# A change to a kernel

A Trainium2 kernel in Tile. Each change is traced through the code before it is run; then its result is given, and at the end why.

## The inputs

From the reference program:

~~~python
D_MODEL = 1024
BATCH = 1
SEQ = 256
DEPTH = 2
N_MIXERS = 2
N_HEADS = 16
HEAD_DIM = D_MODEL // N_HEADS
BLOCK_Q = 128
POOL_WINDOWS = (2, 4, 8, 16)
N_POOL_GROUPS = len(POOL_WINDOWS)
POOL_GROUP = D_MODEL // N_POOL_GROUPS
D_FF = 2816
PLE_DIM = 256
EPS = 1e-6
CHUNK = 64
Q_BLOCK = 128
ROPE_THETA = 10000.0
LN_EPS = 1e-5
RMS_EPS = 1e-6
DN_ALPHA = (2 * DEPTH) ** 0.25
DN_BETA = (8 * DEPTH) ** -0.25
N_MLA = (DEPTH + 1) // 2
N_DSA = DEPTH // 2
MLA_HEADS = 8
MLA_NOPE = 128
MLA_ROPE = 64
MLA_V = 128
MLA_Q_RANK = 384
MLA_KV_RANK = 256
MLA_IN = MLA_Q_RANK + MLA_KV_RANK + MLA_ROPE
DSA_HEADS = 8
DSA_HEAD_DIM = D_MODEL // DSA_HEADS
IDX_HEADS = 8
IDX_DIM = 64
DSA_TOPK_MAX = 256
DSA_HD = DSA_HEADS * DSA_HEAD_DIM
DSA_IN = 3 * DSA_HD + IDX_HEADS * IDX_DIM + IDX_DIM + IDX_HEADS
PEER_HEADS = 8
PEER_NKEYS = 128
PEER_EXPERTS = PEER_NKEYS * PEER_NKEYS
PEER_QDIM = 256
PEER_TOPK = 16
PEER_TOK_BLOCK = 128
_drawn_inputs = setup_inputs
def setup_inputs(seed=0):
    out = dict(first_inputs(seed))
    for name, value in second_inputs(seed + 1).items():
        if name != "x":
            out[name + "_2"] = value
    return out
def setup_inputs(seed=0):
    import zlib
    import numpy as np
    out = dict(_drawn_inputs(seed))
    spreads = {}
    factors = {'q_norm': 3.008,
     'k_norm': 3.19,
     'norm_ple': 3.528,
     'mla_q_norm_2': 8.0,
     'mla_kv_norm_2': 8.0}
    for name, (base, spread) in spreads.items():
        noise = np.random.default_rng([zlib.crc32(name.encode()), seed]).standard_normal(out[name].shape)
        drawn = base * np.exp(spread * noise) if base else spread * noise
        out[name] = __import__('jax').numpy.asarray(drawn.astype(out[name].dtype))
    for name, factor in factors.items():
        out[name] = (out[name] * factor).astype(out[name].dtype)
    return out
~~~

## The kernel

This version passes the check below. Parts that the changes do not touch are left out, as marked.

~~~python
from contextlib import ExitStack
import concourse.bass as bass
import concourse.tile as tile
from concourse import mybir
F32 = mybir.dt.float32
F32R = mybir.dt.float32r
U32 = mybir.dt.uint32
AF = mybir.ActivationFunctionType
ALU = mybir.AluOpType
AX = mybir.AxisListType
PSUM = bass.MemoryType.PSUM
S = 256
NT = 2
D = 1024
KD = D // 128
DFF = 2816
PLE = 256
EPS = 1e-6
LN_EPS = 1e-5
ALPHA = 4 ** 0.25
NEG = -1e30
NKEYS = 128
NEXP = NKEYS * NKEYS
TOPK = 16
PH = 8
WCOLS = 1024
NBLK = 28
PQ_AHEAD = 9
UP_LAG = 17
DVE_UNITS = 0
# ... lines 31 to 37 stand in the diff
OWN = ("tei", "tg", "hg", "isc", "msk", "mx", "kr", "wi")
C_ID = 0
C_TRI = 128
C_ONE = 256
C_SBM = 384
C_CHM = 768
C_IOTA = 1152
C_HALF = C_IOTA + 16
C_END = C_HALF + 2
C_POOL0 = C_END
C_POOL1 = C_POOL0 + 4 * 256
C_ALL = C_POOL1 + 4 * 128
R_END = 2 * (32 + 64)
def _consts():
    import numpy as np
    c = np.zeros((128, C_ALL), np.float32)
    i = np.arange(128)
    c[:, C_ID:C_ID + 128] = np.eye(128)
    c[:, C_TRI:C_TRI + 128] = i[:, None] >= i[None, :]
    c[:, C_ONE:C_ONE + 128] = 1.0
    m = np.zeros((128, 384), np.float32)
    m[:, :128] = np.where(i[:, None] < i[None, :], 0.0, NEG)
    m[:, 256:] = m[:, :128]
    c[:, C_SBM:C_SBM + 384] = m
    q = np.arange(256) // 64
    m = np.zeros((128, 384), np.float32)
    m[:, :128] = np.where(q[None, :128] <= q[:128, None], 0.0, NEG)
    m[:, 128:] = np.where(q[None, :] <= q[128:, None], 0.0, NEG)
    c[:, C_CHM:C_CHM + 384] = m
    t = np.arange(256)
    for g, w in enumerate((2, 4, 8, 16)):
        cnt = np.minimum(t + 1, w).astype(np.float32)
        d = t[None, :] - t[:, None]
        b = np.where((d >= 0) & (d < w), np.float32(1.0) / cnt[None, :], np.float32(0.0))
        b = (b - np.eye(256, dtype=np.float32)).astype(np.float32)
        c[:, C_POOL0 + 256 * g:C_POOL0 + 256 * g + 256] = b[:128]
        c[:, C_POOL1 + 128 * g:C_POOL1 + 128 * g + 128] = b[128:, 128:]
    c[:, C_IOTA:C_IOTA + 16] = np.arange(16)
    c[:, C_HALF] = -0.5
    r = []
    for dim in (64, 128):
        inv = np.power(np.float32(10000.0), -np.arange(0, dim, 2, dtype=np.float32) / np.float32(dim)).astype(np.float32)
        ang = (np.arange(S, dtype=np.float32)[:, None] * inv[None, :]).astype(np.float32)
        r += [np.cos(ang), np.sin(ang)]
    return c, np.concatenate(r, axis=1).astype(np.float32)
class Kernel:
    def __init__(self, ctx, tc, args, cst, rope, out):
        self.tc, self.nc, self.a, self.out = tc, tc.nc, args, out
        nc = self.nc
        pool = lambda n, b=1, **k: ctx.enter_context(tc.tile_pool(name=n, bufs=b, **k))
        self.cp = pool("cst")
        self.bp = pool("blk")
        self.wp = pool("wgt")
        self.sp = pool("sml", 3)
        self.pp = pool("psm", 6, space=PSUM)
        self.tp = pool("pst", 2, space=PSUM)
        ctx.enter_context(tc.manual_schedule())
        self.free_blk = list(range(NBLK))
        self.count = 0
        c = self.cp.tile([128, C_END], F32, name="consts")
        self.c, self.cst = c, cst
        self.ident = c[:, C_ID:C_ID + 128]
        self.mhalf = c[:, C_HALF:C_HALF + 1]
        self.x = [self.blk([128, D]) for _ in range(NT)]
        self.gcol = {}
        self.gc = self.cp.tile([128, 16 + 55 + 64], F32, name="gcols")
        rows = [self.blk([16, 128]), self.blk([55, 128]), self.blk([64, 128])]
        ln = lambda n: args[n].rearrange("l (k p) -> (l k) p", p=128)
        nc.sync.dma_start(rows[0].ap, ln("norm_ffn1"))
        nc.sync.dma_start(c[:, :128], cst[:, :128])
        self.plan_all()
        for i in range(2):
            for t in range(NT):
                nc.sync.dma_start(self.x[t].ap[:, 512 * i:512 * i + 512],
                                  args["x"][0, t * 128:(t + 1) * 128, 512 * i:512 * i + 512])
            self.w_load(1)
        for l in range(2):
# ... lines 115 to 137 left out
        def cols(i, c0, n):
            ps = self.pst()
            nc.tensor.transpose(ps[:, :n], rows[i].ap, self.ident[:n, :n])
            nc.vector.tensor_copy(self.gc[:, c0:c0 + n], ps[:, :n])
# ... lines 142 to 144 left out
        self.defer(8, lambda: cols(1, 16, 55))
        self.defer(9, lambda: cols(2, 71, 64))
    class Blk:
        pass
    def blk(self, shape, dt=F32):
        b = Kernel.Blk()
        b.i = self.free_blk.pop(0)
# ... lines 152 to 177 left out
    def plan_all(self):
# ... lines 179 to 183 left out
        n0 = 0
# ... lines 185 to 213 left out
        self.raw, self.hl, self.hl_blk = {}, {}, {}
        self.pre = {}
        self.n_load = self.n_split = self.n_take = self.n_done = 0
# ... lines 217 to 223 left out
        for n0, nw in blocks:
# ... lines 225 to 247 left out
            t = self.wp.tile([128, kn, nw], F32, name=f"wr{i}", tag="raw", bufs=RAW_BUFS)
# ... lines 249 to 251 left out
    def w_ahead(self, upto, blocks=False):
        nc = self.nc
        upto = min(upto, len(self.plan))
        while self.n_split < upto:
            i = self.n_split
            self.w_load()
            if i >= self.n_load:
                return
            _, kn, nw, split = self.plan[i]
            if split:
                if blocks:
                    self.hl_blk[i] = [self.blk([128, kn, nw], F32R) for _ in range(2)]
                    h, l = (b.ap for b in self.hl_blk[i])
                else:
                    h = self.wp.tile([128, kn, nw], F32R, name=f"wh{i}", tag="wh", bufs=HL_BUFS)
                    l = self.wp.tile([128, kn, nw], F32R, name=f"wl{i}", tag="wl", bufs=HL_BUFS)
                r = self.raw.pop(i)
                nc.scalar.activation(h, r, AF.Copy)
                nc.vector.tensor_tensor(l, r, h.bitcast(F32), ALU.subtract)
                self.hl[i] = (h, l)
            self.n_split += 1
            self.w_mark()
        self.w_load()
# ... lines 275 to 279 left out
    def w_take(self, i):
        assert i == self.n_take
        self.w_ahead(min(i + HL_BUFS - 1, max(i + 1, self.w_cap)))
        self.n_take += 1
        return self.hl.pop(i)
    def w_drop(self, i):
        self.free(self.hl_blk.pop(i, []))
# ... lines 287 to 289 left out
    def w_give_raw(self, i):
        del self.raw[i]
        self.n_take = i + 1
        self.w_mark()
        self.w_load()
    def defer(self, steps, fn):
        self.dq.append([steps, fn])
# ... lines 297 to 306 left out
    def flush(self):
        while self.dq:
            self.dq.pop(0)[1]()
# ... lines 310 to 322 left out
        for n0, nw, groups in blocks:
# ... lines 324 to 334 left out
    def linear(self, name, act, evac, major=()):
# ... lines 336 to 339 left out
        def mm(wi, t, k0, kn, hl):
            if t or not self.pre.pop((wi, t), False):
                for _ in self.mm(ps[t], act, t, hl, k0, kn, nw, last):
                    pass
        for bi, (n0, nw, groups) in enumerate(blocks):
            whole = n0 in self.pre and all((g[0], 0) in self.pre for g in groups)
            ps = [self.pre.pop(n0, None) or self.ps(), self.ps()]
            last = groups[-1][1] + groups[-1][2] - 1
            if bi in major or bi - len(blocks) in major:
                w0 = groups[0][0]
                assert w0 == self.n_take
                self.w_ahead(w0 + len(groups))
                for t in range(NT):
                    for wi, k0, kn in groups:
                        ensure(k0 + kn, t)
                        mm(wi, t, k0, kn, self.hl[wi])
                        if t == NT - 1:
                            self.n_take += 1
                            del self.hl[wi]
                            self.w_drop(wi)
                            self.w_ahead(self.n_take + HL_BUFS - 1)
# ... lines 361 to 376 left out
    def linear_skew(self, name, act, evac):
# ... lines 378 to 381 left out
        tiles = [(n0, nw) + g for n0, nw, groups in blocks for g in groups]
        nt = len(tiles)
        w0 = self.n_take
# ... lines 385 to 387 left out
        def run(t, js):
            n0s = [tiles[j][0] for j in js]
            for i, j in enumerate(js):
# ... lines 391 to 394 left out
                if t == 0:
                    self.w_ahead(w0 + min(i + HL_BUFS, 2 * i + 3, nt))
# ... lines 397 to 406 left out
                if t == 1:
                    used = js[:i + 1]
                    free = next(k for k, j in enumerate(range(again, nt + 1)) if j not in used)
                    self.w_ahead(w0 + nt + min(free, again))
                self.tick()
                if last:
                    evac(n0, nw, ps.pop(n0), t)
# ... lines 414 to 416 left out
        self.n_take = w0 + nt + again
        self.w_mark()
        self.w_load()
    def linear_T(self, name, act, evac, early):
# ... lines 421 to 425 left out
        raw = {}
# ... lines 427 to 438 left out
        def give(bi, gi):
            wi = blocks[bi][2][gi][0]
            if wi is None:
                self.free(first.pop((bi, gi)))
# ... lines 443 to 588 left out
    def prep_next(self, steps):
        if self.xt_next:
            self.xt = self.x_T(self.xt_next.pop(0))
            act = self.xt
            self.defer(steps, lambda: act.ensure(4))
# ... lines 594 to 596 left out
    def lazy(self, fn, steps):
# ... lines 598 to 602 left out
        self.defer(steps, get)
# ... lines 604 to 621 left out
    def ffn(self, i, which):
# ... lines 623 to 639 left out
        def evac_gu(n0, nw, ps):
# ... lines 641 to 647 left out
            for t in range(NT):
# ... lines 649 to 651 left out
                self.defer(3 + t, lambda t=t, g=g: put(t, g, f0 // 128, nw // 128))
# ... lines 653 to 669 left out
    def stick(self):
# ... lines 671 to 679 left out
        def norm(j):
# ... lines 681 to 690 left out
            for t in range(NT):
                self.defer(7 + t, lambda t=t: scale(t))
            for k0 in range(0, 8, 2):
                self.defer(11 + k0 // 2, lambda k0=k0: norm_T(j, k0))
# ... lines 695 to 711 left out
        def evac(n0, nw, ps):
# ... lines 713 to 717 left out
            if c and j == 1:
                self.defer(10, lambda: nc.scalar.preload_act_table_set("natural_log_exp_and_others"))
                self.defer(13, lambda: stage_a(0))
                self.defer(14, lambda: stage_a2(0))
                self.defer(15, lambda: stage_a(1))
                self.defer(16, lambda: stage_a2(1))
# ... lines 724 to 757 left out
        def stage_c(p):
            w = st.pop(p)
# ... lines 760 to 791 left out
    def pool_mix(self):
# ... lines 793 to 802 left out
        def ensure(kmax):
            while done[0] < min(kmax, KD):
# ... lines 805 to 808 left out
                b0 = pm[0].ap[:, 256 * g:256 * g + 256]
                b1 = pm[1].ap[:, 128 * g:128 * g + 128]
                nc.tensor.matmul(p[:, :256], us[0], b0, start=True, stop=False, skip_group_check=True)
                nc.tensor.matmul(p[:, 128:256], us[1], b1, start=False, stop=True, skip_group_check=True)
                self.put_split(pT, k, p[:, :256])
                done[0] += 1
        def evac(n0, nw, ps):
            for t in range(NT):
                nc.scalar.activation(u[t].ap[:, n0:n0 + nw], ps[t], AF.Copy, scale=r()[:, t:t + 1])
            if n0 == 0:
                for k in range(4):
                    self.defer(4 + k, lambda k=k: ensure(k + 1))
# ... lines 821 to 843 left out
    def prep_p(self):
# ... lines 845 to 851 left out
        self.defer(8, go)
# ... lines 853 to 875 left out
    def rope(self, dst, src, t, H, dim, eng2=None):
        nc = self.nc
        hd = dim // 2
        c0 = 0 if dim == 64 else 64
        cos = self.rope_t[:, t, None, c0:c0 + hd].to_broadcast([128, H, hd])
        sin = self.rope_t[:, t, None, c0 + hd:c0 + dim].to_broadcast([128, H, hd])
        x1, x2 = src[:, :, :hd], src[:, :, hd:]
        tmp = self.small([128, 512], "rp", bufs=2)[:, :H * hd].rearrange("p (h d) -> p h d", h=H)
        tm2 = self.small([128, 512], "rp2", bufs=2)[:, :H * hd].rearrange("p (h d) -> p h d", h=H)
        tm3 = self.small([128, 512], "rp3", bufs=2)[:, :H * hd].rearrange("p (h d) -> p h d", h=H)
        nc.gpsimd.tensor_tensor(tm2, x1, sin, ALU.mult)
        nc.gpsimd.tensor_tensor(tm3, x2, cos, ALU.mult)
        nc.vector.tensor_tensor(tmp, x2, sin, ALU.mult)
        nc.vector.tensor_tensor(dst[:, :, :hd], x1, cos, ALU.mult)
        nc.vector.tensor_tensor(dst[:, :, :hd], dst[:, :, :hd], tmp, ALU.subtract)
        nc.vector.tensor_tensor(dst[:, :, hd:], tm3, tm2, ALU.add)
    def softmax_heads(self, scores, v, scale, mask):
        nc = self.nc
        items = [(0, 0, 4), (0, 4, 4)] + [(1, h, 2) for h in range(0, 8, 2)]
        hl = [[] for _ in range(NT)]
        st = {}
        def shape(ap, i):
            return ap.rearrange("p (h c) -> p h c", h=items[i][2])
        def stage_s(i):
            t, h0, nh = items[i]
            kw = 512 // nh
            s = st[i] = self.ps()
            for j in range(nh):
                scores(t, h0 + j, s[:, j * kw:(j + 1) * kw], j == 0)
        def stage_a(i):
            t, h0, nh = items[i]
            kw = 512 // nh
            s = st[i]
            e = self.small([128, 512], "zm")
            m = mask[:, 128 * t:128 * t + kw][:, None, :].to_broadcast([128, nh, kw])
            nc.vector.scalar_tensor_tensor(shape(e, i), shape(s, i), scale, m, op0=ALU.mult, op1=ALU.add)
            nm = self.small([128, 3, nh], "nm")
            nc.vector.tensor_reduce(nm[:, 0], shape(e, i), axis=AX.X, op=ALU.max, negate=True)
            st[i] = (e, nm)
        def stage_e(i):
            nh = items[i][2]
            kw = 512 // nh
            e, nm = st[i]
            for j in range(nh):
                c = slice(j * kw, (j + 1) * kw)
                nc.scalar.activation(e[:, c], e[:, c], AF.Exp, bias=nm[:, 0, j:j + 1], accum_out=nm[:, 1, j:j + 1])
        def stage_n(i):
            t, h0, nh = items[i]
            kw = 512 // nh
            e, nm = st[i]
            nc.vector.reciprocal(nm[:, 2], nm[:, 1])
            if t == 0:
                nc.gpsimd.tensor_tensor(shape(e, i), shape(e, i), nm[:, 2, :, None].to_broadcast([128, nh, kw]), ALU.mult)
                return
            for j in range(nh):
                c = slice(j * kw, (j + 1) * kw)
                nc.scalar.activation(e[:, c], e[:, c], AF.Copy, scale=nm[:, 2, j:j + 1])
        def stage_b(i):
            e, _ = st[i]
            pt = self.pst()
            for c in range(4):
                nc.tensor.transpose(pt[:, c * 128:(c + 1) * 128], e[:, c * 128:(c + 1) * 128], self.ident)
            pT = self.small([128, 512], "w")
            if items[i][0] == 0:
                nc.vector.tensor_copy(pT, pt)
            else:
                nc.scalar.activation(pT, pt, AF.Copy)
            st[i] = pT
        def stage_c(i):
            t, h0, nh = items[i]
            pT = st.pop(i)
            o = self.ps()
            nk = t + 1
            for j in range(nh):
                for kt in range(nk):
                    nc.tensor.matmul(o[:, j * 128:(j + 1) * 128], v(h0 + j, kt),
                                     pT[:, (j * nk + kt) * 128:(j * nk + kt + 1) * 128],
                                     start=(j == 0 and kt == 0), stop=(j == nh - 1 and kt == nk - 1),
                                     skip_group_check=True)
            while len(hl[t]) < 2:
                hl[t].append(self.blk([128, 8, 128], F32R))
            h, l = (b.ap[:, h0:h0 + nh] for b in hl[t])
            src = shape(o[:, :nh * 128], i)
# ... lines 959 to 965 stand in the diff
            fns[op[0]](int(op[1:]))
        def act(k, t):
            return hl[t][0].ap[:, k], hl[t][1].ap[:, k]
        def ensure(k, t=None):
            until("c%d" % ((k - 1) // 4 if t == 0 else 2 + (k - 1) // 2))
        def until(op):
            while op in todo:
                round_()
        act.ensure = ensure
        act.until = until
        act.blocks = hl
        return act
    def rounds(self, fn, lag, n):
        done = [0]
        def ensure(k, t=None):
            while done[0] < min(k, n) + lag:
                fn(done[0])
                done[0] += 1
        return ensure
    def transpose_f32(self, out, srcs, k0, kn):
        nc = self.nc
        pt = self.pst()
        for kk in range(kn):
            for t in range(NT):
                nc.tensor.transpose(pt[:, kk * 256 + t * 128:kk * 256 + (t + 1) * 128], srcs[t](k0 + kk), self.ident)
        nc.scalar.activation(out[k0 // 4].ap[:, k0 % 4:k0 % 4 + kn],
                             pt[:, :kn * 256].rearrange("p (k c) -> p k c", c=256), AF.Copy)
    def half_T(self, src, out):
        nc = self.nc
        nc.gpsimd.memset(out.ap, 0.0)
        pt = self.pst()
        for t in range(NT):
            d = self.small([128, 128], "dup", bufs=2)
            for e in range(2):
                nc.gpsimd.tensor_copy(d[:, 64 * e:64 * e + 64], src[t])
            nc.tensor.transpose(pt[:, t * 128:(t + 1) * 128], d, self.ident)
        for e in range(2):
            p = slice(64 * e, 64 * e + 64)
            nc.scalar.activation(out.ap[p, e], pt[p, :256], AF.Copy)
    def attn_out(self, name, act, layer, drop_qk, drop_v):
        st = [self.small([128, 2, 6], "lns") for _ in range(NT)]
        got = [0] * NT
        def evac(n0, nw, ps, t):
            x = self.x[t].ap[:, n0:n0 + nw]
            self.nc.vector.scalar_tensor_tensor(x, x, ALPHA, ps[:, :nw], op0=ALU.mult, op1=ALU.add)
            self.nc.vector.bn_stats(st[t][:, n0 // 512], x)
            got[t] += 1
            if got[t] == 2:
                self.ln_z(self.x[t], st[t], t)
                self.free(*act.blocks[t])
        self.w_cap = len(self.plan)
        lin = self.linear_skew(name, act, evac)
        for i in range(8):
            next(lin)
            if i == 2:
                act.until("n2")
        ops = self.peer_begin(layer)
        ops["L"] = lambda: next(lin, None)
        ops["E"], ops["F"] = drop_qk, drop_v
        for op in TAIL_ORDER.split():
            if op in ops:
                ops[op]()
            else:
                act.until(op)
        for _ in lin:
            pass
    def ln_rows(self, l, i):
        self.lnr = [self.row_bcast(self.a[n][l, i]) for n in ("ln_gain_2", "ln_bias_2")]
    def ln_cols(self, l, i):
        return self.gcol["ln_gain_2", l, i], self.gcol["ln_bias_2", l, i]
    def ln_z(self, y, st, t):
        nc = self.nc
        mv = self.small([128, 2], "lnm")
        nc.vector.bn_aggr(mv, st)
        r = self.rpow(mv[:, 1:2], 1, "lnr", 1.0, LN_EPS)
        nb = self.small([128, 1], "lnb")
        nc.vector.tensor_scalar(nb, mv[:, 0:1], r, -1.0, op0=ALU.mult, op1=ALU.mult)
# ... lines 1043 to 1074 left out
        self.lnr = None
    def mla(self):
        nc = self.nc
        a = self.a
        xT = self.get_xT()
        h = [self.blk([128, 704]) for _ in range(NT)]
        cqT = self.transpose_in([lambda k, t=t: h[t].ap[:, k * 128:(k + 1) * 128] for t in range(NT)], 3,
                                self.gcol["mla_q_norm_2"])
        ckT = self.transpose_in([lambda k, t=t: h[t].ap[:, 384 + k * 128:384 + (k + 1) * 128] for t in range(NT)], 2,
                                self.gcol["mla_kv_norm_2"])
        def evac(n0, nw, ps):
            for t in range(NT):
                nc.scalar.activation(h[t].ap[:, n0:n0 + nw], ps[t][:, :nw], AF.Copy)
            if n0 == 0:
                self.defer(2, lambda: cqT.ensure(2))
                self.defer(4, lambda: cqT.ensure(3))
        self.linear("mla_in", xT, evac)
        self.flush()
        self.free(*xT.blocks)
        rq = self.lazy(lambda: self.rstd([h[t].ap[:, :384] for t in range(NT)], 384, "rq"), 1)
        rk = self.lazy(lambda: self.rstd([h[t].ap[:, 384:640] for t in range(NT)], 256, "rk"), 7)
        kr = [self.small([128, 64], "kr", bufs=2) for _ in range(NT)]
        krz = self.blk([128, 2, 256])
        def rope_k():
            for t in range(NT):
                self.rope(kr[t][:, None, :], h[t].ap[:, None, 640:704], t, 1, 64)
        self.defer(4, lambda: ckT.ensure(2))
        self.defer(6, rope_k)
        self.defer(12, lambda: self.half_T(kr, krz))
        self.defer(15, lambda: nc.scalar.preload_act_table_set("natural_log_exp_and_others"))
        qn = [self.blk([128, 8, 128]) for _ in range(NT)]
        qr = [self.blk([128, 8, 64]) for _ in range(NT)]
        def scaled(t, out, src, r):
            if t == 0:
                nc.scalar.activation(out, src, AF.Copy, scale=r[:, t:t + 1])
            else:
                nc.vector.tensor_scalar(out, src, r[:, t:t + 1], None, op0=ALU.mult)
        def evac_q(n0, nw, ps):
            hh = n0 // 192
            for t in range(NT):
                src = ps[t][:, :nw].rearrange("p (h d) -> p h d", d=192)
                scaled(t, qn[t].ap[:, hh:hh + 2], src[:, :, :128], rq())
                scaled(t, qr[t].ap[:, hh:hh + 2], src[:, :, 128:], rq())
        self.linear("uq", cqT, evac_q)
        self.flush()
        self.free(*cqT.blocks)
        self.free(*h)
        qnT = [self.blk([128, 4, 256]) for _ in range(2)]
        qrT = [self.blk([128, 4, 256])]
        kT = [self.blk([128, 4, 256]) for _ in range(2)]
        kb = [self.blk([128, 8, 128]) for _ in range(NT)]
        vb = [self.blk([128, 8, 128]) for _ in range(NT)]
        qns = [lambda k, t=t: qn[t].ap[:, k] for t in range(NT)]
        qrs = [lambda k, t=t: qr[t].ap[:, 2 * k:2 * k + 2].rearrange("p h d -> p (h d)") for t in range(NT)]
        ks = [lambda k, t=t: kb[t].ap[:, k] for t in range(NT)]
        for j in range(4):
            self.defer(1 + j, lambda j=j: self.transpose_f32(qnT, qns, 2 * j, 2))
        for j in range(NT):
            self.rope(qr[j].ap, qr[j].ap, j, 8, 64)
        for j in range(2):
            self.defer(6 + j, lambda j=j: self.transpose_f32(qrT, qrs, 2 * j, 2))
        def evac_kv(n0, nw, ps):
            hh = n0 // 256
            for t in range(NT):
                src = ps[t].rearrange("p (h d) -> p h d", d=256)
                for i, b in enumerate((kb, vb)):
                    scaled(t, b[t].ap[:, hh:hh + 2], src[:, :, 128 * i:128 * i + 128], rk())
            self.defer(2, lambda: self.transpose_f32(kT, ks, n0 // 256, 2))
            if n0 == 1024:
                self.defer(1, lambda: oT.until("a0"))
                self.defer(2, lambda: oT.until("e0"))
        def scores(t, hh, s, first):
            c = slice(128 * t, 128 * t + 128)
            q, r = qnT[hh // 4].ap[:, hh % 4, c], qrT[0].ap[:, hh // 2, c]
            kw = slice(0, 128 * (t + 1))
            nc.tensor.matmul(s, q, kT[hh // 4].ap[:, hh % 4, kw], start=first, stop=False, skip_group_check=True)
# ... lines 1151 to 1156 stand in the diff
        self.free(*ckT.blocks)
        self.free(*qn)
        self.free(*qr)
        self.free(*kb)
        self.peer_prep(0)
        self.attn_out("mla_o", oT, 0, lambda: self.free(qnT, qrT, kT, krz), lambda: self.free(vb))
    def dsa(self):
        self.pre_end = True
        self.dsa_pre("end")
    def dsa_pre(self, to=None):
        if self.dsa_steps is None:
            self.dsa_steps = self.dsa_gen()
        for _ in self.dsa_steps:
            if to is None:
                return
    def dsa_gen(self):
        nc = self.nc
        xT = self.x_T_ln(self.ln_cols(0, 1))
        ix = [None] * NT
        qT, kT, qi, qiT = [], [], [], []
        qkv = [[None] * NT for _ in range(3)]
        ki = [self.small([128, 64], "kr", bufs=2) for _ in range(NT)]
        wi = self.small([128, NT, 8], "wi", bufs=1)
        sc = self.small([128, 384], "isc", bufs=1)
        mx = self.small([128, NT, 8, 8], "mx", bufs=1)
        mask = self.small([128, 384], "msk", bufs=1)
        cols = ((0, slice(0, 128)), (1, slice(128, 384)))
        qis = [lambda k, t=t: qi[t].ap[:, 2 * k:2 * k + 2].rearrange("p h d -> p (h d)") for t in range(NT)]
        def idx_rope():
            for t in range(NT):
                self.rope(ki[t][:, None, :], ix[t].ap[:, None, 512:576], t, 1, 64)
                self.rope(qi[t].ap, ix[t].ap[:, :512].rearrange("p (h d) -> p h d", d=64), t, 8, 64)
                nc.vector.tensor_scalar(wi[:, t], ix[t].ap[:, 576:584], 8 ** -0.5 * 64 ** -0.5, None, op0=ALU.mult)
        def idx_head(hh):
            r, z = qiT[0].ap[:, hh // 2], kiz.ap[:, hh % 2]
            p = self.ps()
            nc.tensor.matmul(p[:, :128], r[:, :128], z[:, :128], start=True, stop=True)
            nc.tensor.matmul(p[:, 128:384], r[:, 128:], z, start=True, stop=True)
            rl = self.small([128, 384], "zm")
            nc.scalar.activation(rl, p[:, :384], AF.Relu)
            for t, c in cols:
                src1 = self.c[:, C_CHM:C_CHM + 384][:, c] if hh == 0 else sc[:, c]
                nc.vector.scalar_tensor_tensor(sc[:, c], rl[:, c], wi[:, t, hh:hh + 1], src1,
                                               op0=ALU.mult, op1=ALU.add)
        def idx_top(t, i):
            c = cols[t][1]
            nc.vector.max(mx[:, t, i], sc[:, c])
            nc.vector.match_replace(sc[:, c], mx[:, t, i], sc[:, c], -3e38)
            if t == 1 and i == 7:
                nc.vector.tensor_scalar(mask, sc, -2e38, NEG, op0=ALU.is_gt, op1=ALU.mult)
        def evac(n0, nw, ps, ts=(0, 1)):
            j = n0 // D
            for t in ts:
                if n0 % D == 0 and n0 < 3072:
                    qkv[j][t] = self.blk([128, 8, 128])
                if n0 == 3072:
                    ix[t] = self.blk([128, 584])
                if n0 < 3072:
                    dst = qkv[j][t].ap.rearrange("p h d -> p (h d)")[:, n0 % D:n0 % D + nw]
                else:
                    dst = ix[t].ap[:, n0 - 3072:n0 - 3072 + nw]
                nc.scalar.activation(dst, ps[t][:, :nw], AF.Copy)
            if 1 not in ts:
                return
            if n0 in (512, D + 512):
                for t in range(NT):
                    self.rope_in(qkv[j], t)
                dst = (qT, kT)[j]
                dst += [self.blk([128, 4, 256]) for _ in range(2)]
                srcs = [lambda k, t=t: qkv[j][t].ap[:, k] for t in range(NT)]
                for k in range(4):
                    self.defer(7 + k, lambda k=k: self.transpose_f32(dst, srcs, 2 * k, 2))
                self.defer(11, lambda: self.free(qkv[j]))
                if j == 1:
                    for i, op in enumerate(("a0", "a1", "e1", "n1", "s2")):
                        self.defer(11 + i, lambda op=op: oT.until(op))
            if n0 == 3364:
                self.defer(0, idx_rope)
                self.defer(9, lambda: self.half_T(ki, kiz))
                for k in range(2):
                    self.defer(10 + k, lambda k=k: self.transpose_f32(qiT, qis, 2 * k, 2))
                for hh in range(8):
                    self.defer(13 + hh, lambda hh=hh: idx_head(hh))
                self.defer(21, lambda: nc.scalar.preload_act_table_set("natural_log_exp_and_others"))
                for t in range(NT):
                    for i in range(8):
                        self.defer(22 + 8 * t + i, lambda t=t, i=i: idx_top(t, i))
        for k in (4, 8):
            xT.ensure(k, 0)
            yield
        yield from self.linear_pre("dsa_in", xT, evac)
        yield
        self.ln_rows(0, 1)
        for t in range(NT):
            self.defer(30 + 4 * t, lambda t=t: self.ln_affine(t, nc.gpsimd))
        self.defer(40, self.ln_done)
        qi += [self.blk([128, 8, 64]) for _ in range(NT)]
        qiT.append(self.blk([128, 4, 256]))
        kiz = self.blk([128, 2, 256])
        def scores(t, hh, s, first):
            q, k = qT[hh // 4].ap[:, hh % 4, 128 * t:128 * t + 128], kT[hh // 4].ap[:, hh % 4, :128 * (t + 1)]
            nc.tensor.matmul(s, q, k, start=first, stop=True, skip_group_check=True)
        oT = self.softmax_heads(scores, lambda hh, t: qkv[2][t].ap[:, hh], 128 ** -0.5, mask)
        self.linear("dsa_in", xT, evac, major=(-1,))
# ... lines 1261 to 1266 stand in the diff
        n = self.blk([128, 8, 128])
# ... lines 1268 to 1274 stand in the diff
            b = self.blk([128, PH, 128])
# ... lines 1276 to 1289 stand in the diff
                ap, kn, nw, _ = tiles[len(self.wq)]
                b = self.blk([128, kn, nw])
# ... lines 1292 to 1300 stand in the diff
        a = self.a
        xT = self.x_T_plain(self.ln_cols(layer, 0))
        skT, early = self.skT, self.wq
        assert len(early) == PQ_AHEAD
        qT = [self.blk([128, 2, 2, 256]) for _ in range(2)]
        ready = set()
        units = [(t, h) for t in range(NT) for h in range(PH)]
        nu = len(units)
        eidx, best = {}, {}
        io16 = self.c[:, C_IOTA:C_IOTA + 16]
        def topk(u):
            t, h = units[u]
            p = self.ps()
            for s in range(2):
                nc.tensor.matmul(p[:, s * 128:(s + 1) * 128], qT[h // 2].ap[:, h % 2, s, t * 128:(t + 1) * 128],
                                 skT[s].ap[:, h], start=True, stop=True)
            v = self.small([128, 2, 16], "tv")
            ii = self.small([128, 2, 16], "ti", U32)
            sc = self.small([128, 2, 128], "tsc")
            yield
            for s in range(2):
                src = p[:, s * 128:(s + 1) * 128]
                nc.vector.max(v[:, s, :8], src)
                nc.vector.max_index(ii[:, s, :8], v[:, s, :8], src)
                nc.vector.match_replace(sc[:, s], v[:, s, :8], src, -3e38)
                nc.vector.max(v[:, s, 8:], sc[:, s])
                nc.vector.max_index(ii[:, s, 8:], v[:, s, 8:], sc[:, s])
                yield
            iff = self.small([128, 2, 16], "tif")
            nc.vector.tensor_copy(iff, ii)
            nc.vector.tensor_scalar(iff[:, 0], iff[:, 0], float(NKEYS), float(layer * NEXP), op0=ALU.mult, op1=ALU.add)
            cand = self.small([128, 16, 16], "tc")
            nc.vector.tensor_tensor(cand, v[:, 0, :, None].to_broadcast([128, 16, 16]),
                                    v[:, 1, None, :].to_broadcast([128, 16, 16]), ALU.add)
            cf = cand.rearrange("p a b -> p (a b)")
            bv = self.small([128, 16], "tb", bufs=5)
            pos = self.small([128, 16], "tp", U32)
            c2 = self.small([128, 256], "tc2")
            nc.vector.max(bv[:, :8], cf)
            nc.vector.max_index(pos[:, :8], bv[:, :8], cf)
            ei = self.small([128, 16], "tei", U32, bufs=5)
            if u == 0:
                yield from pick(u, 0, 8, pos, iff, ei)
            else:
                yield
            nc.vector.match_replace(c2, bv[:, :8], cf, -3e38)
            nc.vector.max(bv[:, 8:], c2)
            nc.vector.max_index(pos[:, 8:], bv[:, 8:], c2)
            yield
            yield from pick(u, 8 if u == 0 else 0, 16, pos, iff, ei)
            best[u] = bv
            state["topk"] = u + 1
        def pick(u, k0, k1, pos, iff, ei):
            n = k1 - k0
            ab = self.small([128, 2, n], "tab", U32)
            nc.vector.tensor_scalar(ab[:, 0], pos[:, k0:k1], 4, None, op0=ALU.logical_shift_right)
            nc.vector.tensor_scalar(ab[:, 1], pos[:, k0:k1], 15, None, op0=ALU.bitwise_and)
            abf = self.small([128, 2, n], "tabf")
            nc.vector.tensor_copy(abf, ab)
            oh = self.small([128, 2, n, 16], "toh")
            for s in range(2):
                nc.vector.tensor_tensor(oh[:, s], abf[:, s, :, None].to_broadcast([128, n, 16]),
                                        io16[:, None, :].to_broadcast([128, n, 16]), ALU.is_equal)
                nc.vector.tensor_tensor(oh[:, s], oh[:, s], iff[:, s, None, :].to_broadcast([128, n, 16]), ALU.mult)
                yield
            ef = self.small([128, 2, n], "tef")
            nc.vector.tensor_reduce(ef, oh, axis=AX.X, op=ALU.add)
            nc.vector.tensor_tensor(ei[:, k0:k1], ef[:, 0], ef[:, 1], ALU.add)
            eidx[u] = ei
            state["picked"] = u * TOPK + k1
        def weigh(u, ac):
            bv = best.pop(u)
            m = self.small([128, 4], "tm")
            ge = self.small([128, 16], "tg")
            g = self.small([128, 16], "hg", bufs=3)
            nc.vector.tensor_scalar(m[:, 0:1], bv[:, 0:1], -1.0, None, op0=ALU.mult)
            nc.scalar.activation(ge, bv, AF.Exp, bias=m[:, 0:1], accum_out=m[:, 1:2])
# ... lines 1378 to 1411 left out
        def dot(u, k):
            b = rows.pop(0)
# ... lines 1414 to 1419 left out
            if k == TOPK - 1:
                hg[u] = weigh(u, acs.pop(u))
        def add_up(u, k):
            t, h = units[u]
            b = rows.pop(0)
# ... lines 1425 to 1442 left out
            if h == PH - 1 and k == TOPK - 1:
# ... lines 1444 to 1448 left out
                if u == nu - 1 and layer == 1:
# ... lines 1450 to 1458 left out
        heads = self.linear_T(("pq", layer), xT, evac_q, early)
# ... lines 1460 to 1465 left out
                        self.free(*xT.blocks)
                        xT.blocks = []
                    return
                state["pe"] -= cost or 0
        def first_head():
            while next(heads) is not None:
                pass
        def second_head():
            for _ in range(3):
                if state["more"] and next(heads) is None:
                    state["more"] = False
        def x_back(t):
            for k0 in (0, 4):
                ps = self.pst()
                for kk in range(4):
                    nc.tensor.transpose(ps[:, kk * 128:(kk + 1) * 128], xT(k0 + kk, t), self.ident)
                nc.scalar.activation(self.x[t].ap[:, k0 * 128:(k0 + 4) * 128], ps, AF.Copy)
        def choose():
            step_topk(1, 2)
            issue()
        def first_dot():
            if rows:
                dot(0, state["n"])
                state["n"] += 1
        more = list(range(DSA_MORE))
        def main():
            later = -1
            if layer == 0:
                self.load_cap = self.linears[self.lin_i][1][0][2][0][0] + HL_BUFS + DSA_MORE
            for n in range(state["n"], n_all + UP_LAG):
                run_heads(3000 if n < UP_LAG else 1100)
                step_topk(2 if state["topk"] * TOPK < n + 12 else 1, n // TOPK + 3)
                issue()
                if n < n_all:
                    dot(n // TOPK, n % TOPK)
                if n >= UP_LAG:
                    add_up((n - UP_LAG) // TOPK, (n - UP_LAG) % TOPK)
                if n == state["n"] + 4:
                    x_back(1)
                if state["issued"] == len(seq):
                    self.load_cap = len(self.plan)
                if state["topk"] == nu and qT:
                    self.free(skT, qT)
                    qT.clear()
                    if layer == 0:
                        state["keep"] = 5
                    else:
                        self.ln_rows(layer, 1)
                        later = n + 8
                if layer == 1 and n == later:
                    self.ln_affine(0)
                    self.store(0, 0, D)
                if n < n_all // 2 + UP_LAG:
                    state["keep"] = 2 if len(qT) < 4 or n < 2 * TOPK else 1 if n > n_all // 2 - 10 else 0
                if layer == 0:
                    if n == n_all - 24:
                        state["keep"] = 1
                        self.w_ahead(self.n_take + HL_BUFS)
                    if n_all - 24 <= n < n_all:
                        self.dsa_pre()
                    if n == n_all:
                        state["keep"] = 0
                    if state["issued"] == len(seq) and n >= n_all and len(self.free_blk) > 2 and more:
                        more.pop()
                        self.w_ahead(self.n_split + 1, True)
        self.peer_main = main
        return {"X": lambda: xT.ensure(KD, 0), "H": first_head, "K": choose, "G": second_head, "D": first_dot, "A": lambda: x_back(0),
                "Y": lambda: xT.ensure(KD, 1)}
    def peer(self, layer):
        self.flush()
        self.peer_main()
    def run(self, upto=99):
        steps = []
        for i in range(2):
            steps += [lambda i=i: self.ffn(i, 1), self.stick if i == 0 else self.pool_mix,
                      lambda i=i: self.ffn(i, 2), lambda i=i: self.ple(i)]
        steps += [self.mla, lambda: self.peer(0), self.dsa, lambda: self.peer(1)]
        g = self.gcol
        self.dsa_steps, self.pre_end = None, False
        self.xt_next = []
        for i in range(2):
            self.xt_next += [g["norm_ffn1", i], g["norm_mix", i], g["norm_ffn2", i], g["norm_ple", i]]
        self.xt_next.append(None)
        self.xt = self.x_T(self.xt_next.pop(0))
        for k in (2, 4, 6):
            self.xt.ensure(k)
            self.w_ahead(k // 2)
        self.xt.ensure(8)
        for s in steps[:upto]:
            s()
            self.upto = upto
        self.flush()
        if len(self.linears) > self.lin_i:
            for t in range(NT):
                self.store(t, 0, D)
_INS = ["x", "p", "norm_ffn1", "w_ffn1_gu", "w_ffn1_down", "norm_mix", "w_qkv", "q_norm", "k_norm", "w_o",
        "w_pool_in", "w_pool_grp", "pool_scale", "norm_ffn2", "w_ffn2_gu", "w_ffn2_down", "norm_ple",
        "w_ple_gate", "w_ple_proj", "mla_w_in_2", "mla_q_norm_2", "mla_kv_norm_2", "mla_w_uq_2", "mla_w_ukv_2",
        "mla_w_o_2", "dsa_w_in_2", "dsa_w_o_2", "peer_w_q_2", "peer_sub_keys_2", "peer_w_down_2", "peer_w_up_2",
        "ln_gain_2", "ln_bias_2"]
def build(inputs, upto=99):
    import numpy as np
    import concourse.bacc as bacc
    nc = bacc.Bacc("TRN2", target_bir_lowering=False, num_devices=1)
    arrays, args = {}, {}
    for name in _INS:
        v = np.ascontiguousarray(inputs[name])
        arrays["in_" + name] = v
        args[name] = nc.dram_tensor("in_" + name, v.shape, mybir.dt.from_np(v.dtype), kind="ExternalInput").ap()
    cst, rope = _consts()
    arrays["in_cst"], arrays["in_rope"] = cst, rope
    cst_ap = nc.dram_tensor("in_cst", cst.shape, F32, kind="ExternalInput").ap()
    rope_ap = nc.dram_tensor("in_rope", rope.shape, F32, kind="ExternalInput").ap()
    out = nc.dram_tensor("out_y", (1, S, D), F32, kind="ExternalOutput").ap()
    with tile.TileContext(nc) as tc:
        with ExitStack() as ctx:
            Kernel(ctx, tc, args, cst_ap, rope_ap, out).run(upto)
    return nc, arrays
def kernel(**inputs):
    from concourse.bass_utils import run_bass_kernel_spmd
    nc, arrays = build(inputs)
    r = run_bass_kernel_spmd(nc, [arrays], core_ids=[0])
    return r.results[0]["out_y"]
~~~

## The check

Each version is built for the chip and then run in the instruction-level simulator with its race detector on. The run must end, and the outputs must be finite and agree with the reference within bounds. A version can fail by a data race, a semaphore race, a deadlock, NaN or inf, wrong values, a read of memory that it has not written, or a refusal by the build. The simulator fills memory that was never written with NaN and refuses most reads of bytes that still belong to an earlier tile. Tile gives a tile its slot at its first write; tiles of one tag take their slots in the order in which the code first writes them, while other ready work may be reordered; a deadlock over slots is found when the kernel is built.

## Change 1, to the kernel above

~~~diff
--- before.py
+++ after.py
@@ -31,7 +31,7 @@
 DSA_MORE = 5
 TAIL_ORDER = ("s3 X a3 b2 e3 H K K c2 K G s4 K G s5 E K G K L A n3 K K K a4 e4 b3 D n4 a5 e5 K D c3 L K b4 D n5 K D c4 L K D "
               "b5 K D c5 F L K D K G L D K G L D G L K L D K D K Y D K D")
-ATT_ORDER = ("s0 a0 e0 n0 s1 a1 e1 b0 n1 s2 a2 b1 c0 c1 e2 n2 "
+ATT_ORDER = ("s0 a0 e0 n0 s1 a1 k0 e1 b0 n1 k1 s2 a2 k2 b1 c0 k3 c1 e2 n2 "
              "s3 a3 b2 e3 c2 s4 s5 n3 a4 e4 b3 n4 a5 e5 c3 b4 n5 c4 b5 c5")
 RAW_BUFS = 5
 HL_BUFS = 5
@@ -959,7 +959,7 @@
             nc.scalar.activation(h, src, AF.Copy)
             nc.vector.tensor_tensor(l, src, h.bitcast(F32), ALU.subtract)
         fns = {"s": stage_s, "a": stage_a, "e": stage_e, "n": stage_n, "b": stage_b, "c": stage_c,
-               "w": lambda i: self.w_ahead(self.n_take + i)}
+               "k": lambda i: self.keys_T(i)}
         todo = ATT_ORDER.split()
         def round_():
             op = todo.pop(0)
@@ -1151,6 +1151,7 @@
             nc.tensor.matmul(s, r, krz.ap[:, hh % 2, kw], start=False, stop=True, skip_group_check=True)
         oT = self.softmax_heads(scores, lambda hh, t: vb[t].ap[:, hh], 192 ** -0.5, self.c[:, C_CHM:C_CHM + 384])
         self.w_cap = self.n_take + 6
+        self.peer_keys(0)
         self.linear("ukv", ckT, evac_kv)
         oT.until("a0")
         self.flush()
@@ -1261,6 +1262,7 @@
         self.flush()
         self.free(*xT.blocks)
         self.free(ix, qi, qiT, kiz)
+        self.peer_keys(1)
         self.peer_prep(1)
         self.attn_out("dsa_o", oT, 1, lambda: self.free(qT, kT), lambda: self.free(qkv[2]))
     def rope_in(self, blks, t):
@@ -1268,7 +1270,7 @@
         self.rope(n.ap, blks[t].ap, t, 8, 128)
         self.free(blks[t])
         blks[t] = n
-    def peer_prep(self, layer):
+    def peer_keys(self, layer):
         nc = self.nc
         sk = []
         for s in range(2):
@@ -1276,14 +1278,18 @@
             nc.gpsimd.dma_start(b.ap, self.a["peer_sub_keys_2"][layer, s].rearrange("h n d -> n h d"))
             sk.append(b)
         self.skT = skT = [self.blk([128, PH, 128]) for _ in range(2)]
-        self.wq = []
-        def keys_T(s, h0):
+        def keys_T(i):
+            s, h0 = i // 2, i % 2 * 4
             pt = self.pst()
             for hh in range(4):
                 nc.tensor.transpose(pt[:, hh * 128:(hh + 1) * 128], sk[s].ap[:, h0 + hh], self.ident)
             nc.scalar.activation(skT[s].ap[:, h0:h0 + 4], pt.rearrange("p (h n) -> p h n", n=128), AF.Copy)
             if h0:
                 self.free(sk[s])
+        self.keys_T = keys_T
+    def peer_prep(self, layer):
+        nc = self.nc
+        self.wq = []
         def load():
             tiles = self.early["pq", layer]
             while len(self.wq) < PQ_AHEAD and len(self.free_blk) > 1:
@@ -1292,9 +1298,6 @@
                 nc.sync.dma_start(b.ap, ap)
                 self.wq.append(b)
         self.load_wq = load
-        for s in range(2):
-            for h0 in (0, 4):
-                self.defer(3 + 2 * s + h0 // 4, lambda s=s, h0=h0: keys_T(s, h0))
         load()
     def peer_begin(self, layer):
         nc = self.nc
~~~

### Trace

1. The hunks in order.
- `ATT_ORDER` gains `k0 k1 k2 k3`: k0 between `a1` and `e1`, k1 between `n1` and `s2`, k2 after `a2`, k3 between `c0` and `c1`.
- `fns` loses the unused `"w"` and gains `"k": lambda i: self.keys_T(i)`, looked up at the call.
- `mla` calls `self.peer_keys(0)` before `self.linear("ukv", ...)`.
- `dsa` calls `self.peer_keys(1)` after its linear, flush and frees.
- `peer_prep` splits. `peer_keys` takes two `sk` blocks, issues two gpsimd DMAs and takes two `skT` blocks. `keys_T(i)` uses one `pst` bank, four transposes and one ScalarE copy. `peer_prep` keeps `self.wq` and the `load` closure.
- The four deferred `keys_T` calls disappear.

2. Index map of `keys_T(i)`: `s, h0 = i // 2, i % 2 * 4`. i=0 gives (0,0), i=1 gives (0,4), i=2 gives (1,0), i=3 gives (1,4). These are the four pairs of the removed loops. `if h0: self.free(sk[s])` frees sk[0] at i=1 and sk[1] at i=3. The parse `fns[op[0]](int(op[1:]))` turns "k3" into `keys_T(3)`. This part closes.

3. Operands of `keys_T`. The transpose reads `sk[s].ap[:, h0 + hh]`, a [128,128] fp32 SBUF slice, and writes 128 fp32 columns of PSUM. Four of them fill 512 columns, 2 KiB, exactly one bank. ScalarE reads that bank and writes SBUF. The Trainium skill's PSUM page allows both accesses, and it limits a matmul output to one bank. The key DMA goes through gpsimd into SBUF, with runs of 128 floats. All legal.

4. Layer 0, does the key load precede k0? `self.peer_keys(0)` stands before `self.linear("ukv", ckT, evac_kv)`. The earliest `oT.until` is deferred from `evac_kv` at `n0 == 1024`, and asks only for `a0` and `e0`. At that point todo has lost "s0 a0 e0", so k0 is still ahead. k0 to k3 come in `attn_out`. At `i == 2`, `act.until("n2")` runs everything through n2, which includes all four if they have not run. `self.keys_T` is then layer 0's closure. The `topk` that reads `skT[s].ap[:, h]` comes from `peer_begin`, created after those eight `next(lin)` calls, so every skT half is written first. Layer 0 closes.

5. Layer 0, blocks. NBLK is 28. Visible live blocks during ukv: x 2, krz 1, qn 2, qr 2, qnT 2, qrT 1, kT 2, kb 2, vb 2, a total of 16, plus ckT, whose block count is in left-out lines. The new sk and skT add 4, giving 20 plus ckT. The attention outputs in `stage_c` (4 blocks) come after the frees of ckT, qn, qr and kb. ckT holds only two chunks of 256 columns in high and low form, so it is small. Room appears sufficient, although the exact total cannot be formed.

6. Layer 1: `dsa_gen` builds its own `oT = self.softmax_heads(...)`, so `todo = ATT_ORDER.split()` starts afresh with the same k0 to k3. In `evac`, at `n0 == D + 512` (j == 1), the loop `for i, op in enumerate(("a0", "a1", "e1", "n1", "s2"))` defers `oT.until(op)` at 11 to 15 steps. Trace of todo:
- until("a0"): s0 a0.
- until("a1"): e0 n0 s1 a1.
- until("e1"): k0 e1.
- until("n1"): b0 n1.
- until("s2"): k1 s2.

So k0 and k1 belong to the deferred work of the `dsa_in` linear.

7. Can that deferred work wait until `peer_keys(1)`? After the linear come `self.flush()`, then two frees, then `self.peer_keys(1)`. `flush` is `while self.dq: self.dq.pop(0)[1]()`, so it drains every deferred call. Whether during ticks or in the flush, k0 and k1 always run before `peer_keys(1)`. No timing in left-out lines can alter this, because the dsa_in columns include block D + 512.

8. What does `self.keys_T` name at that moment? The only assignment is `self.keys_T = keys_T` in `peer_keys`, last executed by `peer_keys(0)` in `mla`. The attribute exists, so Python raises no error. The closure holds layer 0's `sk` and `skT`.

9. State of those objects. Layer 0's sk[0] was given back at its own k1, and skT by `self.free(skT, qT)` in `main` when `state["topk"] == nu`. Their block numbers went to later users: `blk` pops from `self.free_blk`, and layer 0's peer phase, the DSA q/k/v blocks and others draw on the same 28 numbers. The stale k0 issues four transposes reading old `sk[0]` and a ScalarE write to old `skT[0]`. k1 does the same and calls `self.free(sk[0])` a second time, so unless the unseen `free` guards against it, one number is listed twice.

10. What does a late access to a replaced tile do? Lines 152 to 177, the body of `blk`, are left out. `blk` takes a shape and dtype each time, and `self.bp` is a tile pool, which suggests a new tile per call in the slot of number b.i. A slot passes to its next tile only after every access of the earlier one. The successor of sk[0] is first written in the layer 0 peer phase or soon after, and must wait for the stale transposes. Those stand on the TensorE queue behind DSA matmuls and read-modify steps that need the peer layer's output. `tc.manual_schedule()` makes TensorE issue its instructions in the order in which the kernel wrote them. That closes a cycle: successor write, peer 0 result, DSA projection, stale transpose, release of sk[0], successor write. skT[0] gives the same cycle through the ScalarE write.

11. Does the second effect come earlier? In layer 1, todo no longer holds k0 or k1 when `attn_out` runs, so only k2 and k3 use the new closure. New skT[1] is filled, but new skT[0] is never written. `topk` with s=0 reads `skT[0].ap[:, h]`, memory nobody wrote under that name. That is a certain fault too, beside the slot cycle, which is found when the kernel is built. If the hidden `blk` instead reused fixed storage, this or overwritten live data would show.

12. Remaining: `peer_prep` keeps `load()`, and both callers still call it. `nc = self.nc` is defined in both methods. The k stages take `pst` slots between `b` stages; each `pst` tile is consumed at once by its copy, so two slots are enough.

13. Weighing: layer 0 is sound. In layer 1 the order runs k0 and k1 with layer 0's closure on every schedule. The first fault expected is a slot wait that can never be satisfied, ahead of the read of the unwritten skT[0]. Forecast: deadlock at the build, with an unwritten or stale read as the main alternative.

Verdict before the run: it deadlocks (chance of passing: 3 in 100).

### Result

The version deadlocked.

~~~text
DeadlockException: Deadlock detected!
Tile wr363_9783 (needed by I-9784, InstDMACopy from kernel.py::249) is waiting for a slot of tag 'raw' of pool 'wgt' (bufs=5); all of that tag's slots are held by wr358_8602, wr359_8619, wr360_9014, wr361_9020, wr362_9026.
Tile b681_8669 (needed by I-9092, InstActivation from kernel.py::1460) is waiting for a slot of tag 'blk18' of pool 'blk' (bufs=1); all of that tag's slots are held by b618_8284.
Tile b775_9154 (needed by I-9157, InstDMACopy from kernel.py::1411) is waiting for a slot of tag 'blk10' of pool 'blk' (bufs=1); all of that tag's slots are held by b750_8977.
If the tiles on a line above must be live at the same time, raise bufs= for their tag or give some of them another tag.
  line 1589, in kernel: nc, arrays = build(inputs)
  line 1583, in build: with tile.TileContext(nc) as tc:
~~~

## Trying a fix

Step 10 found this cycle. Slot blk18 is held by b618_8284, likely layer 0's sk[0] or skT[0], kept by the stale k0 and k1; the raw and blk10 waits likely follow. Moving both behind s2, the last stage deferred in dsa, puts them after peer_keys(1).

~~~diff
--- before.py
+++ after.py
@@ -32,5 +32,5 @@
 TAIL_ORDER = ("s3 X a3 b2 e3 H K K c2 K G s4 K G s5 E K G K L A n3 K K K a4 e4 b3 D n4 a5 e5 K D c3 L K b4 D n5 K D c4 L K D "
               "b5 K D c5 F L K D K G L D K G L D G L K L D K D K Y D K D")
-ATT_ORDER = ("s0 a0 e0 n0 s1 a1 k0 e1 b0 n1 k1 s2 a2 k2 b1 c0 k3 c1 e2 n2 "
+ATT_ORDER = ("s0 a0 e0 n0 s1 a1 e1 b0 n1 s2 k0 a2 k1 b1 k2 c0 k3 c1 e2 n2 "
              "s3 a3 b2 e3 c2 s4 s5 n3 a4 e4 b3 n4 a5 e5 c3 b4 n5 c4 b5 c5")
 RAW_BUFS = 5
~~~

The deferred calls in dsa stop at s2, so all four key stages run in attn_out with the current layer's closure, before topk. Early live blocks in layer 0's attn_out are 10, plus 4 key blocks, 9 query weights and 4 attention outputs: 27 of 28. The remaining risk is a hidden ordering or slot wait in left-out lines, such as the extra blocks held through ukv. Chance of passing: 87 in 100.

The patched version passed the check.

The run confirms that the build ends and the outputs agree once k0 and k1 stand behind s2; the patched version was not run on a chip. It does not show which tile held blk18, or that the 27-block estimate is complete: both rest partly on left-out lines. The patch cures the fault and gives up the places of k0 to k2 among the earlier stages. A later `oT.until` added in `dsa` could bring it back.

## Why change 1 failed

The deciding rule is Tile's: a slot passes on only after its tile's last access. `self.keys_T` keeps the closure that `peer_keys` stored last, so a call from an order that each layer replays can add an access to tiles already given back. Before the change, `keys_T` was local and was deferred in `peer_prep` right after its own blocks were taken, so no earlier attention stage could reach it.

On a chip. The build stops while the instructions are being ordered, so no program exists and nothing reaches a chip.

The trace in hindsight. The forecast was right: the build deadlocked. Steps 6 to 10 decided it, and they hold. Step 10 rested on the left-out body of `blk`; the tags with bufs=1 in the message now support one slot per block number. Step 5's total stayed open for lack of `ckT`'s count, and the patched version passes with the four blocks still taken before `ukv`. Step 9's double free and step 11's unwritten `skT[0]` were not seen in a run of their own; in the patched version all four key stages of layer 1 come after `peer_keys(1)`, so neither arises.

To carry over. When a local closure becomes an attribute that several phases call, trace each phase's calls against the moment the attribute is rebound, and check that every call reaches the blocks of its own phase and none already freed.
